# A change to a kernel

A Trainium2 kernel in raw Bass. Each change is traced through the code before it is run; then its result is given, and at the end why.

## The inputs

From the reference program:

~~~python
D_MODEL = 1024
BATCH = 1
SEQ = 512
DEPTH = 1
EPS = 1e-6
NEG = -1e30
A_HEADS = 8
A_KV_HEADS = 2
A_HEAD_DIM = 64
WINDOW = 128
BLOCK = 128
N_BUCKETS = 32
MAX_DISTANCE = 128
B_HEADS = 8
Q_LORA = 384
KV_LORA = 256
NOPE_DIM = 64
ROPE_DIM = 32
V_DIM = 64
ROPE_THETA = 10000.0
A_WIDTH = A_HEADS * A_HEAD_DIM
B_WIDTH = B_HEADS * V_DIM
MIX_WIDTH = A_WIDTH + B_WIDTH
IN_SPLITS = (A_WIDTH, A_KV_HEADS * A_HEAD_DIM, A_KV_HEADS * A_HEAD_DIM, Q_LORA, KV_LORA, ROPE_DIM)
IN_WIDTH = sum(IN_SPLITS)
N_EXPERTS = 16
EXPERT_FF = 1024
CAPACITY_FACTOR = 2
GRID_W = 64
CTX_LEN = 256
N_MIXERS = 2
A_HEADS_2 = 4
A_DK = 128
A_DV = 256
N_DIR = 2
CHUNK = 64
D_FF = 2816
A_PROJ = 2 * A_HEADS_2 * A_DK + A_HEADS_2 * A_DV + D_MODEL + 2 * N_DIR * A_HEADS_2
N_A = sum(1 for i in range(DEPTH) if i % N_MIXERS == 0)
N_B = DEPTH - N_A
_drawn_inputs = setup_inputs
def setup_inputs(seed=0):
    out = dict(first_inputs(seed))
    for name, value in second_inputs(seed + 1).items():
        if name != "x":
            out[name + "_2"] = value
    return out
def setup_inputs(seed=0):
    import zlib
    import numpy as np
    out = dict(_drawn_inputs(seed))
    spreads = {}
    factors = {'a_sink': 8.0,
     'b_mod_2': 3.183,
     'g_mix_2': 3.853,
     'g_ffn_2': 5.35,
     'a_head_gain_2': 8.0,
     'f_b_conv_2': 8.0}
    for name, (base, spread) in spreads.items():
        noise = np.random.default_rng([zlib.crc32(name.encode()), seed]).standard_normal(out[name].shape)
        drawn = base * np.exp(spread * noise) if base else spread * noise
        out[name] = __import__('jax').numpy.asarray(drawn.astype(out[name].dtype))
    for name, factor in factors.items():
        out[name] = (out[name] * factor).astype(out[name].dtype)
    return out
~~~

## The kernel

This version passes the check below. Parts that the changes do not touch are left out, as marked.

~~~python
from contextlib import ExitStack
import math
import numpy as np
import concourse.bass as bass
from concourse import mybir
F32 = mybir.dt.float32
F32R = mybir.dt.float32r
ALU = mybir.AluOpType
ACT = mybir.ActivationFunctionType
AX = mybir.AxisListType
P = 128
S = 512
D = 1024
NT = S // P
KD = D // P
HALF = 512
# ... lines 17 to 33 left out
SLOT = 2048
RINGN = 16
# ... lines 36 to 45 left out
SHARED = {
# ... lines 47 to 49 left out
    "pe_route": "pe_wo pe_h2T pe_lp pe_lg pe_affT pe_posT",
# ... lines 51 to 74 left out
    "act_ctx": "ssqc rscs xc hcT vc",
# ... lines 76 to 81 left out
class Marks:
# ... lines 83 to 90 left out
    def inc(self, name, key=0, by=1):
        shared = SEM_OF.get(name, name)
        self.count[shared] = self.count.get(shared, 0) + by
        self.here[name, key] = self.count[shared]
        return self.sem(name), by
    def at(self, name, key=0):
        return self.sem(name), self.value(name, key)
    def value(self, name, key):
        assert not self.known or (name, key) in self.known, (name, key)
# ... lines 100 to 123 left out
def program(nc, I, out, known):
# ... lines 125 to 129 left out
    with ctx:
        M = Marks(nc, ctx, known)
        inc, at = M.inc, M.at
        base = -(-nc.sbuf_base // 32) * 32
        SB = ctx.enter_context(nc.sbuf_tensor("sb", [P, WORDS], F32))
# ... lines 135 to 144 left out
        def sb(off, *shape):
            n = int(np.prod(shape))
            v = SB[:, off:off + n]
            if len(shape) == 2:
                return v.rearrange("p (a b) -> p a b", a=shape[0])
            if len(shape) == 3:
                return v.rearrange("p (a b c) -> p a b c", a=shape[0], b=shape[1])
            return v
        def view(v, *shape):
            return v.rearrange("p (a b) -> p a b", a=shape[0])
        def bank(b, n=HALF):
            return PS[:, b * HALF:b * HALF + n]
# ... lines 157 to 196 left out
        assert where[0] <= T16, where[0] - T16
        hot, outside, bvec = modrow[:, 0, :], modrow[:, 1, :], modrow[:, 2, :]
        w_in, w_in_lo, w_in_hi = (view(v[:, 0:KD * 1440], KD) for v in (RAW, R_LOW, R_MID))
        w_qb = sb(W_QB, 3, 768)
        w_kvb = sb(W_KVB, 2, 1024)
        w_o = view(place("raw_o", W_O, KD * D, F32)[:, :], KD)
        w_mod = [sb(o, 3072) for o in (0, 3072, 6144, W_O, W_O + 3072)]
        x_res = sb(XR, NT, D)
        xT_hi = [place(f"r_xhi{k}", T16 + k * S, S, F32R) for k in range(KD)]
        xT_lo = [place(f"r_xlo{k}", QKV + k * S, S, F32R) for k in range(KD)]
        junk = sb(QKV + 7168, D)
        zsq = sb(XR, NT, QKW)
        zqk = sb(Z, NT, QKW)
        zr = sb(Z + NT * QKW, NT, ZR)
        cqT = sb(Z, 5, S)
        qTa = sb(QKV, 4, S)
        kz = sb(QKV + 2048, 2, S)
        bias = sb(QKV + 4096, AH, 384)
        pA = sb(XR, 8, 384)
        ptA = sb(T16 + 2048, 4, 384)
        oT = view(place("x_ot", T16, KD * S, F32)[:, :], KD)
        wo_hi, wo_lo = view(R_LOW[:, 0:KD * D], KD), view(R_MID[:, 4096:4096 + KD * D], KD)
        oT_hi = [R_LOW[:, 8192 + k * S:8192 + (k + 1) * S] for k in range(4)] \
            + [place(f"r_oh{k}", o, S, F32R)[:, :] for k, o in enumerate((Z + 4096, Z + 4608, Z + 5120, SPARE))]
        oT_lo = [R_TOP[:, k * S:(k + 1) * S] for k in range(KD)]
        qb = sb(QKV, NT, 768)
        kb = sb(QKV + 3072, NT, 768)
        vb = sb(QKV + 6144, NT, 512)
        pB = [sb(o, S) for o in (SPARE, SPARE + S, SPARE + 2 * S, Z + 4096)]
        pT = [[sb(XR + 2048 * g + 1024 * e, NT, 256) for e in range(2)] for g in range(2)]
        sqB = [sb(XR + 2560, 1280), sb(XR + 1024, 1280)]
        rope_t = sb(XR, 4 * 128)
        qkT_hi, qkT_lo = ([[place(f"r_{part}{j}{h}", o + 1024 * n + 512 * j, S, F32R)[0:BW, :] for j in range(2)]
                           for h, o in enumerate((Z, Z + 2048, RING + 6 * SLOT, RING + 7 * SLOT))] for n, part in enumerate(("bh", "bl")))
        sqA = sb(9216, 2, 4, P)
        sumO = sb(10240, 2, S)
        sqG = sb(11264, 2, 256)
        rO = mxA[:, 0:8]
        h2 = sb(Z, NT, D)
        h2T = sb(QKV + 4096, 2, KD, P)
        g2row = sb(QKV + 6144, D)
        junk2 = sb(SPARE + 512, D)
        lpart = [sb(SPARE + 1536 + P * i, P) for i in range(2)]
        lsel = max8.rearrange("p a b -> p (a b)")
        wr_g = csil
        rows16 = sb(Z + 4096, 2, S)
        scan16, work = rows16[0:16, 0, :], rows16[0:16, 1, :]
        sel = sb(SPARE, S)[0:16, :]
# ... lines 245 to 250 stand in the diff
        h2lo = [place(f"r_h2lo{t}", Z + t * D, D, F32R) for t in range(NT)]
        xeT = sb(Z + 4096, 2, KD, CAP)
        YEHI, YE = QKV + 4096, QKV + 5120
        yehi = place("r_yehi", YEHI, D, F32R)
        yelo = place("r_yelo", YE, D, F32R)
        ye = sb(YE, D)
        xe = place("x_rows", YEHI, D, F32)
        actT = [sb(Z + 4096, 4, P), sb(Z + 5120, 4, P)]
        GT = place("r_gt", SPARE, S, F32R)
        sil = act = sb(SPARE + 512, S)
        onehot = view(place("r_onehot", SPARE + 1024, NT * P, F32R)[:, :], NT)
        MDX = MDV + 1
        vm = sb(12288, 6 * MH, MDX).rearrange("p (t h) c -> p t h c", h=MH)
        kTm = sb(18456, MH, S)
        qTm = sb(20504, MH, S)
        kr = sb(MODROW, MH, NT, MDK)
        krc = sb(SPARE, NCT, MH * MDK)
# ... lines 268 to 274 stand in the diff
        Mn_lo = place("r_mnl", QKV + 6656, S, F32R)[0:36, :]
        ident_r = place("r_id", QKV + 7680, 40, F32R)[0:36, :]
        refs = sb(QKV + 7936, 7, 36)[0:36, :, :]
        gates = sb(Z, 5, ALLN)
        osig = sb(Z, NT, D)
        xs = sb(T16, NT, D)
        ym = sb(T16, NT, D)
        decay = [sb(QKV + 4096, 2, S), sb(QKV, 2, S)]
        qs = [sb(QKV + 5120, 2, S), sb(QKV + 1024, 2, S)]
        kp = [sb(o, 2 * 5, MDK).rearrange("p (d t) c -> p d t c", d=2) for o in (Z + 4096, QKV + 2048)]
        def state_at(h, d, i):
            n = 4 * d + i
            if n == 7:
                return sb(SPARE + 1024 + MDX * (h % 2), MDX)
            return sb((22552, 8192)[h % 2] + MDX * n, MDX)
        ccol, floor = (v.rearrange("p (n d h) -> p n d h", n=NT, d=2) for v in (negA, sumA))
        smalls = st2.rearrange("p a t h -> p (a t h)")
        acol = smalls[:, 0:48].rearrange("p (t d h) -> p t d h", t=6, d=2)
        refcol = smalls[:, 48:80].rearrange("p (i d h) -> p i d h", i=4, d=2)
        gcolm = st.rearrange("p t c -> p (t c)")[:, 0:24].rearrange("p (i d h) -> p i d h", i=3, d=2)
        rM = mxA
        rsv = rs.rearrange("p (n h) -> p n h", h=MH)
        bmrow = sb(QKV + 7168, 2, HALF)
        GATE_AT = [(m // 4, m % 4, n) for n, m in enumerate((4, 5, 10, 11))]
        ga_b = sb(QKV, 2, D)
        gfin = sb(QKV + 2048, D)
        conv = view(CONV[:, :], 3, S)
        def b_unit(u):
            g, j = divmod(u, 4)
            return 2 * (g // 2) + j // 2, 2 * (g % 2) + j % 2
        def a_width(b):
            return (2 if b // 2 in (0, NT - 1) else 3) * P
        PROJ = [("k", 0), ("k", 1), ("q", 0), ("q", 1)] + [("v", j) for j in range(4)] + [("o", j) for j in range(4)]
        def p_raw(n):
            return RAW[:, n % 3 * 2048:(n % 3 + 1) * 2048]
        def p_lo(n):
            return R_LOW[:, n % 3 * 2048:(n % 3 + 1) * 2048]
        def p_hi(n):
            return R_LOW[:, 6144 + n % 3 * 2048:6144 + (n % 3 + 1) * 2048]
        def proj_end(n):
            kind, j = PROJ[n]
            if kind in "vo":
                return ("pe_" + kind, (j // 2, 5 if kind == "v" else 3)) if j % 2 else ("pe_" + kind + "h", j // 2)
            return {"k": ("pe_kc", (j, 1)), "q": ("pe_ql", 2 * j + 1)}[kind]
        hT_hi = [R_H[:, k * S:(k + 1) * S] for k in range(KD)]
        hT_lo, hT_x = ([place(f"r_h{n}{k}", T16 + k * S, S, dt)[:, :] for k in range(KD)] for n, dt in (("l", F32R), ("x", F32)))
        hcT_hi = [R_H[:, 4096 + k * CTXN:4096 + (k + 1) * CTXN] for k in range(KD)]
# ... lines 322 to 361 left out
        bank_of = {}
        EXPERT_ORDER = [("g", 0), ("u", 0), ("g", 1), ("u", 1), ("y", 0), ("y", 1)]
        @block.tensor
        def _(pe):
# ... lines 366 to 403 left out
            for half in range(2):
# ... lines 405 to 407 left out
                for k in range(KD):
# ... lines 409 to 421 left out
                    for i in range(6):
                        t, c, kk = (i // 3, i % 3, k) if half == 0 else (2 + k // 4, (6 * (k % 4) + i) // 8, (6 * k + i) % 8)
                        if kk == 0:
                            nb(("z", t, c), ("z_a" if c == 1 else "z_d", (t, c)))
                        tok, col = slice(t * P, (t + 1) * P), slice(c * ZCH, (c + 1) * ZCH)
                        mm = split_product(bank(bank_of["z", t, c], ZCH), xT_hi[kk][:, tok], xT_lo[kk][:, tok],
                                           w_in_hi[:, kk, col], w_in_lo[:, kk, col], kk == 0, kk == KD - 1)
                        if kk == KD - 1:
# ... lines 430 to 470 left out
            for b in range(8):
# ... lines 472 to 478 left out
                for i in range(4):
                    x = nb(("At", b, i), ("ptA_" + "da"[i % 2], (b, i)), banks=5)
                    pe.wait_ge(*at("Ap", (b, i)))
                    for kk in range(nk):
                        tr = pe.transpose(bank(x)[:, kk * P:(kk + 1) * P], pA[:, 4 * (b % 2) + i, kk * P:(kk + 1) * P], ident)
                    tr.then_inc(*inc("pe_At", (b, i)))
                x = nb(("Ao", b), ("oTa", b), banks=5)
                for i0 in (0, 2):
                    for i in (i0, i0 + 1):
                        pe.wait_ge(*at("ptA_" + "da"[i % 2], (b, i)))
                    for kk in range(nk):
                        for i in (i0, i0 + 1):
                            o = PS[64 * (i % 2):64 * (i % 2) + 64, x * HALF + (i // 2) * P:x * HALF + (i // 2 + 1) * P]
                            mm = pe.matmul(o, zr[:, lo + kk, g * AD:(g + 1) * AD], ptA[:, i, kk * P:(kk + 1) * P],
                                           start=(kk == 0), stop=(kk == nk - 1), skip_group_check=True)
# ... lines 494 to 552 left out
            def b_values(g):
                x = fixed(7, ("Bo", g), ("oTb", g))
                for kk in range(NT):
                    for e in range(2):
                        if kk == 0:
                            pe.wait_ge(*at("ptB", 4 * g + 2 * e + 1))
                        h = 2 * (g // 2) + e
                        mm = pe.matmul(PS[64 * e:64 * e + 64, x * HALF:x * HALF + 256], vb[:, kk, h * VD:(h + 1) * VD],
                                       pT[g % 2][e][:, kk, :], start=(kk == 0), stop=(kk == NT - 1), skip_group_check=True)
                mm.then_inc(*inc("pe_Bo", g))
            def out_squares(i):
                x = fixed(7 if i else 4, ("on", i), ("rO1", i))
                pe.wait_ge(*(at("sumG", 7) if i else at("sumA", 3)))
                for t in range(NT):
                    mm = pe.matmul(bank(x)[:, t:t + 1], sumO[:, i, t * P:(t + 1) * P], ones[:, 0:1], start=True, stop=True)
                mm.then_inc(*inc("pe_on", i))
# ... lines 569 to 571 left out
            out_squares(0)
            for u in range(3):
                b_scores(u)
            for u in range(32):
                if u < 29:
                    b_scores(u + 3)
                x = fixed(3 + u % 2, ("Bt", u), ("ptB", u))
                pe.wait_ge(*at("Bp", u))
                for kk in range(NT):
                    tr = pe.transpose(bank(x)[:, kk * P:(kk + 1) * P], pB[u % 4][:, kk * P:(kk + 1) * P], ident)
                tr.then_inc(*inc("pe_Bt", u))
                if u == 24:
                    turn_mod()
                if u % 8 in (0, 3) and u < 24:
                    b_heads(u // 8 * 2 + u % 8 // 3 + 2)
                if u % 4 == 1 and u > 4:
                    b_values(u // 4 - 1)
            b_values(7)
            def out_product(t, part, hfs=(0, 1)):
                for hf in hfs:
                    x = nb(("wo", t, part, hf), ("x1", (t, part, hf)), banks=7)
                    tok, col = slice(t * P, (t + 1) * P), slice(hf * HALF, (hf + 1) * HALF)
                    for k in range(4 * part, 4 * part + 4):
                        if t == 0 and hf == 0:
                            pe.wait_ge(*at("wol", k))
                            pe.wait_ge(*at("oTl", k))
                        mm = split_product(bank(x), oT_hi[k][:, tok], oT_lo[k][:, tok], wo_hi[:, k, col], wo_lo[:, k, col],
                                           k == 4 * part, k == 4 * part + 3)
                    mm.then_inc(*inc("pe_wo", (t, part, hf)))
            def turn_context(ks):
                for tt in range(NCT):
                    pe.wait_ge(*at("xc", tt))
                for k in ks:
                    if k % 2 == 0:
                        x = nb(("hcT", k // 2), ("hcT", k + 1), banks=7)
                    for tt in range(NCT):
                        o = k % 2 * CTXN + tt * P
                        tr = pe.transpose(bank(x)[:, o:o + P], xc[tt][:, k * P:(k + 1) * P], ident)
                    if k % 2:
                        tr.then_inc(*inc("pe_hcT", k // 2))
            def turn_affinities():
                x2 = nb("affT", ("affT", 0), banks=7)
                pe.wait_ge(*at("aff"))
                for t in range(NT):
                    tr = pe.transpose(PS[0:16, x2 * HALF + t * P:x2 * HALF + (t + 1) * P], aff[:, t, :], ident)
                tr.then_inc(*inc("pe_affT"))
            def context_values():
                pe.wait_ge(*at("w_vc"))
                for k in range(KD):
                    pe.wait_ge(*at("hcT", k))
# ... lines 622 to 628 stand in the diff
                        if k == KD - 1:
                            mm.then_inc(*inc("pe_vc", tt))
            def turn_rows(t, khs=(0, 1)):
                for kh in khs:
                    x = nb(("h2T", t, kh), ("h2T_" + "ad"[kh], t), banks=7)
                    pe.wait_ge(*at("x1", (t, 1, kh)))
                    for k in range(4):
                        tr = pe.transpose(bank(x)[:, k * P:(k + 1) * P], x_res[:, t, (4 * kh + k) * P:(4 * kh + k + 1) * P], ident)
                    tr.then_inc(*inc("pe_h2T", (t, kh)))
            def logit_parts(t):
                pe.wait_ge(*at("h2T_d", t))
                pe.wait_ge(*at("h2T_a", t))
                o = nb(("lp", t), ("lpe", t), banks=7) * HALF
                for k in range(KD):
                    j = k % 4
                    mm = pe.matmul(PS[32 * j:32 * j + 32, o:o + P], wr_g[:, k, :], h2T[:, t % 2, k, :],
                                   start=(k < 4), stop=(k >= 4), skip_group_check=True)
                mm.then_inc(*inc("pe_lp", t))
            def logit_sums(t):
                pe.wait_ge(*at("lpe", t))
# ... lines 649 to 658 stand in the diff
            out_product(1, 1)
            turn_rows(0)
            out_product(2, 1)
            turn_rows(1)
            logit_parts(0)
            out_product(3, 1, (0,))
            turn_rows(2)
            logit_parts(1)
            logit_sums(0)
            out_product(3, 1, (1,))
            logit_parts(2)
            logit_sums(1)
            turn_rows(3)
            logit_sums(2)
            turn_context(range(4))
            logit_parts(3)
            turn_context((4, 5))
            logit_sums(3)
            turn_context((6, 7))
            turn_affinities()
            context_values()
            def run_on(b, count):
                for _ in range(count):
                    pe.matmul(bank(b), h2hi[0][:, 0:P], h2hi[0][:, 0:HALF], start=True, stop=True)
            pe.wait_ge(*at("h2hi", 0))
            x = nb("posT", ("posT", 0), banks=7)
            run_on(x, 6)
            pe.wait_ge(*at("pos"))
            for t in range(NT):
                tr = pe.transpose(bank(x)[:, t * 16:(t + 1) * 16], posr.bitcast(F32)[:, t * P:(t + 1) * P], ident[0:16, 0:16])
            tr.then_inc(*inc("pe_posT"))
            run_on(nb("idle", ("posT", 0), banks=7), 5)
            def gather(i):
                pe.wait_ge(*at("x_onehot", i))
                for hf in range(2):
                    claim(6 + hf, ("x_xe_" + "da"[hf], i))
                    for t in range(NT):
                        if i == 0:
                            pe.wait_ge(*at("h2hi", t))
                            pe.wait_ge(*at("h2lo", t))
                        for part in (h2hi, h2lo):
                            mm = pe.matmul(bank(6 + hf), onehot[:, t, :], part[t][:, hf * HALF:(hf + 1) * HALF],
                                           start=(t == 0 and part is h2hi), stop=(t == NT - 1 and part is h2lo))
                    mm.then_inc(*inc("x_pe_xe", (i, hf)))
                claim(5, ("x_gcol", i))
                for t in range(NT):
                    mm = pe.matmul(bank(5, 16), onehot[:, t, :].bitcast(F32), aff[:, t, :], start=(t == 0), stop=(t == NT - 1))
                mm.then_inc(*inc("x_pe_g", i))
            def turn_xe(i):
                pe.wait_ge(*at("x_xe_d", i))
                pe.wait_ge(*at("x_xe_a", i))
                for j in range(2):
                    claim(6 + j, ("x_xT_" + "da"[j], i))
                    for q in range(4):
                        tr = pe.transpose(bank(6 + j)[:, q * P:(q + 1) * P], xe[:, 512 * j + q:512 * (j + 1):4], ident)
                    tr.then_inc(*inc("x_pe_xT", (i, j)))
            def turn_act(i, e):
                claim(3, ("x_aT", (i, e)))
                pe.wait_ge(*at("x_act", (i, e)))
                for fb in range(4):
                    tr = pe.transpose(bank(3)[:, fb * P:(fb + 1) * P], act[:, fb:512:4], ident)
                tr.then_inc(*inc("x_pe_aT", (i, e)))
            def scatter(i, n):
                t, hf = divmod(n, 2)
                if n == 0:
                    pe.wait_ge(*at("x_GT", i))
                if n < 2:
                    pe.wait_ge(*at("x_yhi", (i, n)))
                    pe.wait_ge(*at("x_ylo", (i, n)))
                b = claim(scatter_bank(i, n), ("x_add", (i, n)))
                pe.matmul(bank(b), GT[:, t * P:(t + 1) * P], yehi[:, hf * HALF:(hf + 1) * HALF], start=True, stop=False)
                pe.matmul(bank(b), GT[:, t * P:(t + 1) * P], yelo[:, hf * HALF:(hf + 1) * HALF],
                          start=False, stop=True).then_inc(*inc("x_pe_sc", (i, n)))
            def weights(i, n, b, lhsT, adds=None):
                for ch in range(4):
                    c = 24 * i + 4 * n + ch
                    if c % 2 == 0:
                        pe.wait_ge(*at(f"w_slot{c % RINGN // 2}", c))
                    for kk in range(2):
                        k = 2 * ch + kk
                        if c == NCHUNK - 1:
# ... lines 740 to 746 stand in the diff
                        scatter(i - 1, adds + ch)
            def tokens(e):
                return lambda k: xeT[:, e, k, :]
            def hidden(e):
                return lambda k: actT[e][:, k % 4, CAP * (k // 4):CAP * (k // 4) + CAP]
            gather(0)
            turn_xe(0)
            for i in range(PAIRS):
                pe.wait_ge(*at("x_xT_d", i))
                pe.wait_ge(*at("x_xT_a", i))
                weights(i, 0, claim(0, ("x_sil", (i, 0))), tokens(0))
                weights(i, 1, claim(1, ("x_act", (i, 0))), tokens(0), adds=0)
                weights(i, 2, claim(2, ("x_sil", (i, 1))), tokens(1), adds=4)
                turn_act(i, 0)
                claim(4, ("x_GT", i))
                pe.wait_ge(*at("x_selcur", i))
                pe.matmul(bank(4), selcur, posr, start=True, stop=True).then_inc(*inc("x_pe_posb", i))
                weights(i, 3, claim(0, ("x_act", (i, 1))), tokens(1))
                if i + 1 < PAIRS:
                    gather(i + 1)
                pe.wait_ge(*at("x_aT", (i, 0)))
                weights(i, 4, claim(1, ("x_ye_a", (i, 0)), ("x_ye_d", (i, 0))), hidden(0))
                turn_act(i, 1)
                if i + 1 < PAIRS:
                    turn_xe(i + 1)
                pe.wait_ge(*at("x_aT", (i, 1)))
                weights(i, 5, claim(2, ("x_ye_a", (i, 1)), ("x_ye_d", (i, 1))), hidden(1))
            pe.wait_ge(*at("x_GT", PAIRS - 1))
            claim(3, ("x_aT", (PAIRS - 1, 1)))
            for _ in range(9):
                pe.matmul(bank(3), GT[:, 0:P], GT[:, :], start=True, stop=True)
            owner[3] = ()
            for n in range(8):
                scatter(PAIRS - 1, n)
            turn[0] = 0
            lat = hT_hi, hT_lo, S
            con = hcT_hi, hcT_lo, CTXN
            def gate_parts(hi, lo, n, name):
                x = nb("p" + name, ("gp" + name[1], 0))
                for n_, h in enumerate((hi, lo)):
                    for k in range(KD):
                        mm = pe.matmul(PS[0:32, x * HALF:x * HALF + n], wg_both[:, k, :], h[k],
                                       start=(n_ == 0 and k == 0), stop=(n_ == 1 and k == KD - 1))
                mm.then_inc(*inc("pe_p" + name))
            def gate_sums(n, name):
                x = nb(name, (name, 0))
# ... lines 793 to 846 left out
            def m_columns():
# ... lines 848 to 851 left out
                for n, rows in enumerate(blocks):
                    tr = pe.transpose(bank(x)[:, n * 36:(n + 1) * 36], rows, ident[0:36, 0:36])
# ... lines 854 to 889 left out
            def wide_product(kind, j, tt, rows, t, parts):
# ... lines 891 to 893 left out
                hi, lo, c = rows[0], rows[1], slice(t * P, (t + 1) * P)
# ... lines 895 to 904 left out
            for m_, (kind, j) in enumerate(PROJ):
# ... lines 906 to 924 left out
                elif kind in "kq":
# ... lines 926 to 1062 left out
            for q, (kind, j) in enumerate(PIECES):
# ... lines 1064 to 1071 left out
                elif kind == "up":
# ... lines 1073 to 1080 left out
                elif j == 4:
# ... lines 1082 to 1100 left out
        def _(eng):
# ... lines 1102 to 1106 left out
            def rows(dst, r, name, n):
                eng.dma_start(dst[r:r + n, :], I[name].rearrange("a (r c) -> (a r) c", c=P)).then_inc(*inc("vec1_in", "last", 16))
            eng.dma_start(v1[C_LN1:C_LN1 + 8, :], I["ln1_g"].rearrange("a (r c) -> (a r) c", c=P)).then_inc(*inc("ln1_in", 0, 16))
            rows(v1, C_CQ, "cq_norm_g", 3)
            rows(v1, C_CKV, "ckv_norm_g", 2)
            rows(v1, C_OA, "out_a_g", 4)
            rows(v1, C_OB, "out_b_g", 4)
            rows(v1, C_GMIX, "g_mix_2", 8)
            rows(v1, C_GFFN, "g_ffn_2", 8)
            rows(v1, C_BMOD, "b_mod_2", 48)
            rows(v1, C_C, "c_2", 8)
# ... lines 1118 to 1318 left out
            def context_cols(ks):
                for k in ks:
                    eng.wait_ge(*at("pe_hcT", k // 2))
                    o = k % 2 * CTXN
                    act_(hcT[:, k, :], bank(bank_of["hcT", k // 2])[:, o:o + CTXN], ACT.Identity, scale=gsc[:, k:k + 1],
                         bias=mc[:, 1, k:k + 1]).then_inc(*inc("hcT", k))
            for t in range(NT):
# ... lines 1326 to 1345 left out
                if t == 0:
                    eng.wait_ge(*at("xc_in"))
                    for tt in range(NCT):
                        if tt:
                            eng.wait_ge(*at("ssqc", tt - 1))
                        act_(sb(SLOT_AT[7], D), xc[tt], ACT.Square, accum_out=ssq[:, 12 + tt:13 + tt]).then_inc(*inc("ssqc", tt))
# ... lines 1352 to 1362 left out
            for tt in range(NCT):
                eng.wait_ge(*at("pe_vc", tt))
                copy(vc[:, tt, :], bank(bank_of["vc", tt])).then_inc(*inc("vc", tt))
# ... lines 1366 to 1636 left out
        def _(eng):
# ... lines 1638 to 1838 left out
            mean_eps(rO[:, 0:4], bank(bank_of["on", 0], 4), HALF).then_inc(*inc("rO1", 0))
            def b_normalise(u):
                eng.wait_ge(*at("Be", u))
                ve.reciprocal(sumB[:, u:u + 1], sumB[:, u:u + 1]).then_inc(*inc("Brec", u))
                eng.wait_ge(*at("Brec", u))
                ve.tensor_scalar(pB[u % 4], pB[u % 4], sumB[:, u:u + 1], None, ALU.mult).then_inc(*inc("Bp", u))
            for u in range(3):
                b_max(u)
            b_normalise(0)
            for u in range(32):
                if u < 31:
                    b_normalise(u + 1)
                if u < 29:
                    b_max(u + 3)
                if u % 8 in (2, 5) and u < 24:
                    b_rest(u // 8 * 2 + u % 8 // 5 + 2)
                if u >= 16 and u % 4 == 0:
                    sum_b(u // 4 - 2)
                if u == 24:
                    mod_cols()
                if 9 <= u < 19 and u % 3 == 0:
                    wo_rest((u - 9) // 3)
                if u in (10, 13, 16, 19):
                    o_rest((u - 10) // 3)
            sum_b(6)
            sum_b(7)
            for k in range(4, KD):
                wo_rest(k)
                o_rest(k)
            eng.wait_ge(*at("pe_on", 1))
            mean_eps(rO[:, 4:8], bank(7, 4), HALF).then_inc(*inc("rO1", 1))
            eng.wait_ge(*at("rO2"))
            ve.reciprocal(rO, rO).then_inc(*inc("rO3"))
            eng.wait_ge(*at("rO3"))
            ve.tensor_reduce(lsel, ident.rearrange("p (j c) -> p c j", j=4)[:, 0:16, :], AX.X, ALU.add).then_inc(*inc("lsel"))
            eng.wait_ge(*at("x_again"))
            eng.wait_ge(*at("g2_in"))
            def rows_evac(t):
                eng.wait_ge(*at("pe_h2T", (t, 1)))
                if t >= 2:
                    eng.wait_ge(*at("pe_lp", t - 2))
                ve.tensor_copy(h2T[:, t % 2, 4:8, :], bank(bank_of["h2T", t, 1]).rearrange("p (k q) -> p k q", k=4)).then_inc(*inc("h2T_d", t))
            def h2_rest(t):
                eng.wait_ge(*at("h2hi", t))
                ve.tensor_tensor(h2lo[t][:, :], h2[:, t, :], h2hi[t][:, :].bitcast(F32), ALU.subtract).then_inc(*inc("h2lo", t))
            def x1_add(t, part, hf):
                o = x_res[:, t, hf * HALF:(hf + 1) * HALF]
                if part:
                    eng.wait_ge(*at("x1", (t, 0, hf)))
# ... lines 1888 to 1895 stand in the diff
                if t == 1:
                    eng.wait_ge(*at("ssqc", NCT - 1))
                    mean_eps(rs[:, 12:14], ssq[:, 12:14], D).then_inc(*inc("rsce"))
                for hf in range(2):
                    x1_add(t, 1, hf)
                    if hf == 0:
                        eng.wait_ge(*at("ssq2", (t, 0)))
                        mean_eps(rs[:, c], ssq[:, 4 + 2 * t:5 + 2 * t], D).then_inc(*inc("rs2h", t))
                        if t == NT - 1:
                            rows_evac(2)
                            h2_rest(2)
                if t in (1, 2):
                    rows_evac(t - 1)
                if t == 1:
                    eng.wait_ge(*at("rscs"))
                    ve.reciprocal(rs[:, 12:14], rs[:, 12:14]).then_inc(*inc("rsc"))
                eng.wait_ge(*at("rs2h", t))
                eng.wait_ge(*at("ssq2", (t, 1)))
                ve.scalar_tensor_tensor(rs[:, c], ssq[:, 5 + 2 * t:6 + 2 * t], 1.0 / D, rs[:, c], ALU.mult, ALU.add).then_inc(*inc("rs2e", t))
                if t == NT - 1:
                    rows_evac(3)
                eng.wait_ge(*at("rs2s", t))
                ve.reciprocal(rs[:, c], rs[:, c]).then_inc(*inc("rs2", t))
                eng.wait_ge(*at("rs2", t))
                for hf in range(2):
                    s_ = slice(hf * HALF, (hf + 1) * HALF)
                    ve.scalar_tensor_tensor(h2[:, t, s_], x_res[:, t, s_], rs[:, c], g2row[:, s_], ALU.mult, ALU.mult).then_inc(*inc("h2", (t, hf)))
                if t in (1, 2):
                    h2_rest(t - 1)
            eng.wait_ge(*at("pe_lg", 3))
            lgt = bank(7, 64).rearrange("p (t e) -> p t e", t=NT)
            ve.tensor_tensor(tmp64, lgt, rs[:, 4:8].unsqueeze(2).broadcast_to([P, NT, 16]), ALU.mult).then_inc(*inc("lgw"))
            eng.wait_ge(*at("lgw"))
            ve.tensor_reduce(sm4[:, 0:4], tmp64, AX.X, ALU.max).then_inc(*inc("lgx"))
            eng.wait_ge(*at("lgx"))
            ve.tensor_tensor(tmp64, tmp64, sm4[:, 0:4].unsqueeze(2).broadcast_to([P, NT, 16]), ALU.subtract).then_inc(*inc("lgm"))
            eng.wait_ge(*at("lge"))
            ve.tensor_reduce(sm4[:, 4:8], tmp64, AX.X, ALU.add).then_inc(*inc("lgs"))
            eng.wait_ge(*at("lgs"))
            ve.reciprocal(sm4[:, 4:8], sm4[:, 4:8]).then_inc(*inc("lgr"))
            eng.wait_ge(*at("lgr"))
            ve.tensor_tensor(aff, tmp64, sm4[:, 4:8].unsqueeze(2).broadcast_to([P, NT, 16]), ALU.mult).then_inc(*inc("aff"))
            eng.wait_ge(*at("affT"))
            for r in range(CAP // 8):
                if r:
                    eng.wait_ge(*at("topk", 2 * r - 1))
                ve.max(max8[0:16, r % 2, :], work).then_inc(*inc("topk", 2 * r))
# ... lines 1943 to 2092 left out
                ve.tensor_tensor_scan(TM, CC, CC, 0.0, ALU.max, ALU.max).then_inc(*inc("mm"))
                eng.wait_ge(*at("mm"))
                ve.tensor_tensor(BC, BC, TM, ALU.add).then_inc(*inc("bm"))
            def m_rows():
# ... lines 2097 to 2113 left out
                ve.tensor_copy(gates[bwd, 1, 0:S], gates[bwd, 4, CTXN:ALLN][:, ::-1]).then_inc(*inc("cn", "rows"))
                eng.wait_ge(*at("cn", "rows"))
# ... lines 2116 to 2336 left out
        def _(eng):
# ... lines 2338 to 2340 left out
            def rows(dst, r, name, n):
                eng.dma_start(dst[r:r + n, :], I[name].rearrange("a (r c) -> (a r) c", c=P)).then_inc(*inc("vec_in", "last", 16))
            eng.dma_start(v2[C_CONV:C_CONV + 66, :], I["f_w_conv_2"].rearrange("a k (r c) -> (a k r) c", c=P)).then_inc(*inc("vec_in", "last", 16))
            rows(v2, C_BCONV, "f_b_conv_2", NF)
            rows(v2, C_HG, "a_head_gain_2", 8)
            rows(v2, C_LN2, "ln2_g", 8)
# ... lines 2347 to 2368 left out
            eng.wait_ge(*at("hcT", KD - 1))
            eng.dma_start(hc_dram, hcT.rearrange("p k q -> p (k q)")).then_inc(*inc("hc_out", 0, 16))
            eng.wait_ge(*at("vc", NCT - 1))
            eng.dma_start(vc_dram, vc.rearrange("p t f -> p (t f)")).then_inc(*inc("vc_out", 0, 16))
# ... lines 2373 to 2417 left out
                eng.wait_ge(*at("ym", 12 + t))
                a = eng.tensor_tensor(v, v, osig[:, t, 3 * MDV:4 * MDV], ALU.mult)
            a.then_inc(*inc("yo"))
            for a in range(2):
                cols = slice(256 * a, 256 * a + 256)
                for k in range(0, KD, 2):
                    eng.wait_ge(*at("hh", (a, k)))
                    eng.tensor_tensor(hF_lo[k][:, cols], hF_x[k][:, cols], hF_hi[k][:, cols].bitcast(F32), ALU.subtract).then_inc(*inc("hl", (a, k)))
            for f in range(NF):
                eng.wait_ge(*at("gh", f))
                eng.tensor_tensor(g_lo(f), conv[:, f % 3, :], g_hi(f).bitcast(F32), ALU.subtract).then_inc(*inc("gl_lo", f))
        @block.sync
        def _(sp):
            sp.dma_start(SB[:, PERS:PERS + P + CAP + 1 + 128], I["const_a"]).then_inc(*inc("const_in", 0, 16))
            xv = I["x"].rearrange("a (t p) d -> p (a t) d", p=P)
            for t in range(NT):
                sp.dma_start(x_res[:, t, :], xv[:, t, :]).then_inc(*inc(f"x_in{t}", 0, 16))
            wv = I["w_in"].rearrange("a (k p) n -> p (a k) n", p=P)
            for j in range(5):
                k = slice(W_PART[j], W_PART[j + 1])
                sp.dma_start(w_in[:, k, :], wv[:, k, :]).then_inc(*inc(f"w_in{j}", 0, 16))
                if j == 1:
                    sp.dma_start(modrow[0:32, 0:2, :].rearrange("p a b -> p (a b)"), I["const_b"][0:32, :]).then_inc(*inc("hot_in", 0, 16))
                    sp.dma_start(relb[0:32, :], I["rel_bias"]).then_inc(*inc("relb_in", 0, 16))
            sp.wait_ge(*at("bvec_out"))
            sp.dma_start(bias, bass.AP(bvec_dram.tensor, P - 1, [[S - 1, P], [P * S, AH], [1, 384]])).then_inc(*inc("bias_in", 0, 16))
            wm = I["w_mod_2"].rearrange("a (k p) n -> p (a k) n", p=P)
            sp.wait_ge(*at("pe_z", (3, 2)))
            for m in range(16):
                if m == 14:
                    sp.dma_start(w_qb, I["w_qb"].rearrange("a (k p) n -> p (a k) n", p=P)).then_inc(*inc("w_qb", 0, 16))
                    sp.dma_start(w_kvb, I["w_kvb"].rearrange("a (k p) n -> p (a k) n", p=P)).then_inc(*inc("w_kvb", 0, 16))
                    sp.dma_start(wr, I["w_router"].rearrange("a (k p) n -> p (a k) n", p=P)).then_inc(*inc("wr_in", 0, 16))
                if m >= 5:
                    sp.wait_ge(*at("pe_mod", m - 5))
                sp.dma_start(w_mod[m % 5], wm[:, m // 2, (m % 2) * 3072:(m % 2 + 1) * 3072]).then_inc(*inc(f"w_mod{m % 5}", m, 16))
            sp.wait_ge(*at("pe_mod", 14))
            sp.dma_start(w_o, I["w_o"].rearrange("a (k p) n -> p (a k) n", p=P)).then_inc(*inc("w_o", 0, 16))
            experts = [I[n].rearrange("a e (c p j) f -> (a e) c p (j f)", p=P, j=4) for n in ("w_gate", "w_up", "w_down")]
            def expert_load(c, halves=None):
                kind, e = EXPERT_ORDER[c % 24 // 4]
                s = c % RINGN
                rows = experts["guy".index(kind)][c // 24 * 2 + e, c % 4 // 2]
                if RINGN <= c < 2 * RINGN or c == NCHUNK - 2:
                    for i in range(2):
                        sp.wait_ge(*at("x_used", c + i - RINGN))
# ... lines 2464 to 2475 stand in the diff
                        sp.dma_start(sb(RING_AT[s + i], SLOT), rows[:, i * SLOT:(i + 1) * SLOT]).then_inc(*inc(f"w_slot{s // 2}", c, 16))
            sp.wait_ge(*at("pe_Bo", 7))
            sp.dma_start(x_res, xv).then_inc(*inc("x_again", 0, 16))
            sp.dma_start(g2row, I["ln2_g"].broadcast_to([P, D])).then_inc(*inc("g2_in", 0, 16))
            for r, j4, i in GATE_AT:
                sp.dma_start(bmrow[32 * j4:32 * j4 + 1, r - 1, :], I["b_mod_2"][:, (4 * r + j4) * HALF:(4 * r + j4 + 1) * HALF]).then_inc(*inc("bmod_in", 0, 16))
            sp.wait_ge(*at("pe_on", 1))
            expert_load(10, (1,))
# ... lines 2484 to 2502 stand in the diff
            expert_load(4)
            sp.wait_ge(*at("pe_hcT", KD // 2 - 1))
            expert_load(12, (0,))
            sp.wait_ge(*at("pe_vc", "half"))
            expert_load(6, (0,))
            sp.wait_ge(*at("pe_vc", NCT - 1))
            expert_load(6, (1,))
            sp.wait_ge(*at("hc_out"))
            expert_load(12, (1,))
            for c in range(RINGN, NCHUNK, 2):
                expert_load(c)
            ow = I["a_w_out_2"].rearrange("a (k p) n -> p (a k) n", p=P)
            uw = I["f_w_up_2"].rearrange("a (k p) n -> p (a k) n", p=P)
            freed = {8: proj_end(11), 9: ("pe_w2", (0, 3)), 10: ("pe_w2", (1, 3))}
            for q in range(3, len(PIECES)):
                freed[8 + q] = piece_end(q - 3)
            def piece(n):
                dst = view(w_raw(n - 8), KD)
                if n in freed:
                    sp.wait_ge(*at(*freed[n]))
                if PIECES[n - 8][0] == "up":
                    lo = PIECES[n - 8][1] * 256
                    sp.dma_start(dst[:, :, 0:256], uw[:, :, lo:lo + 256]).then_inc(*inc(f"big{n % 3}", n, 16))
                    sp.dma_start(dst[:, :, 256:512], uw[:, :, FF + lo:FF + lo + 256]).then_inc(*inc(f"big{n % 3}", n, 16))
                else:
                    f0 = 4 * PIECES[n - 8][1]
                    nf = min(4, NF - f0)
                    sp.dma_start(view(w_raw(n - 8), 4)[:, 0:nf, :], dwn[:, f0:f0 + nf, :]).then_inc(*inc(f"big{n % 3}", n, 16))
            dwn = I["f_w_down_2"].rearrange("a (f p) n -> p (a f) n", p=P)
            for n, (kind, j) in enumerate(PROJ):
                sp.wait_ge(*(at(*proj_end(n - 3)) if n >= 3 else at("x_used", NCHUNK - 10 + n)))
                if n == 3:
                    for t in range(NCT):
                        sp.dma_start(vm[:, t, 0:2, 0:MDV], vc_dram[:, t * HALF:(t + 1) * HALF].rearrange("p (h c) -> p h c", h=2)).then_inc(*inc("vc_in", 0, 16))
                if kind in "kq":
                    lo = {"k": 512, "q": 0}[kind] + 256 * j
                    rows = view(p_raw(n), KD), aw[:, :, lo:lo + 256]
                else:
                    lo = {"v": 1024, "o": 2048}[kind] + HALF * (j // 2)
                    rows = view(p_raw(n), 4), aw[:, j % 2 * 4:j % 2 * 4 + 4, lo:lo + HALF]
                sp.dma_start(*rows).then_inc(*inc(f"proj{n % 3}", n, 16))
                if n == 1:
                    sp.wait_ge(*at("x_used", NCHUNK - 5))
                    for i in range(2):
                        sp.dma_start(hc_half[i][:, :], hc_dram[:, 4 * CTXN * i:4 * CTXN * (i + 1)]).then_inc(*inc("hc_in", 0, 16))
            sp.wait_ge(*at(*proj_end(11)))
# ... lines 2549 to 2585 left out
~~~

## The check

Each version is built for the chip and then run in the instruction-level simulator with its race detector on. The run must end, and the outputs must be finite and agree with the reference within bounds. A version can fail by a data race, a semaphore race, a deadlock, NaN or inf, wrong values, a read of memory that it has not written, or a refusal by the build. The simulator fills memory that was never written with NaN and refuses most reads of bytes that still belong to an earlier tile. The race detector takes semaphore waits and drains, with what follows from them, as order. Queue order serves between TensorE's matmuls and transposes, except in the row-tile case below; on another engine it does not order a compute instruction's write after an earlier compute instruction's read, whatever the distance. It also counts as data races, when nothing orders them, two engines on one PSUM bank and 32-partition quadrant, reads included; two matmuls from different row tiles of one tiling mode into one bank and quadrant; and two Pool instructions in which different Q7 cores both read or both write the same 16 partitions, the cores being counted from each operand's start partition. A wait on an engine's compute instruction covers its earlier compute instructions. Most reads of SBUF or PSUM bytes last written under another tensor's name are refused, padding included.

## Change 1, to the kernel above

~~~diff
--- before.py
+++ after.py
@@ -245,6 +245,16 @@
         SLOT_AT = [RING + SLOT * n for n in range(12)] + [T16, T16 + SLOT]
         RING_AT = SLOT_AT[10:14] + [MODROW, QKV + 6144] + SLOT_AT[0:10]
         ring = [sb(o, 2, D) for o in RING_AT]
+        BY_COLS = (0, 6, 8, 14)
+        def cols_place(s):
+            pair = s - s % 2
+            assert RING_AT[pair + 1] == RING_AT[pair] + SLOT
+            return sb(RING_AT[pair], 4, D)[:, :, s % 2 * HALF:(s % 2 + 1) * HALF]
+        def expert_cols(c, kk, hf):
+            s = c % RINGN
+            if c < 2 * RINGN and s - s % 2 in BY_COLS:
+                return cols_place(s)[:, 2 * kk + hf, :]
+            return ring[s][:, kk, hf * HALF:(hf + 1) * HALF]
         posr = place("r_posr", TABS, S, F32R)[0:16, :]
         selcur = place("r_selcur", SELCUR, P, F32R)[0:16, :]
         h2hi = [place(f"r_h2hi{t}", QKV + t * D, D, F32R) for t in range(NT)]
@@ -268,7 +278,7 @@
         xc = [sb(SLOT_AT[6], D), sb(SLOT_AT[6] + D, D)]
         hcT = sb(SLOT_AT[7], KD, CTXN)
         vc = sb(YE, NCT, HALF)
-        w_vc = sb(SLOT_AT[0], KD, HALF)
+        w_vc = [cols_place(6 + i) for i in range(2)]
         xn = sb(12288, NT, D)
         Mn = sb(QKV + 7168, S)[0:36, :]
         Mn_hi = place("r_mnh", QKV + 6144, S, F32R)[0:36, :]
@@ -622,7 +632,7 @@
                     for tt in range(NCT):
                         if k == 0:
                             nb(("vc", tt), ("vc", tt), banks=7)
-                        mm = pe.matmul(bank(bank_of["vc", tt]), hcT[:, k, tt * P:(tt + 1) * P], w_vc[:, k, :],
+                        mm = pe.matmul(bank(bank_of["vc", tt]), hcT[:, k, tt * P:(tt + 1) * P], w_vc[k // 4][:, k % 4, :],
                                        start=(k == 0), stop=(k == KD - 1))
                         if k == KD // 2 - 1 and tt == NCT - 1:
                             mm.then_inc(*inc("pe_vc", "half"))
@@ -649,10 +659,11 @@
                 o = 7 * HALF + 16 * t
                 pe.matmul(PS[:, o:o + 16], lpart[t % 2], lsel, start=True, stop=True).then_inc(*inc("pe_lg", t))
             pe.wait_ge(*at("wr_g"))
-            for t in range(NT):
-                out_product(t, 0)
-                if t == 0:
-                    out_squares(1)
+            for hf in range(2):
+                for t in range(NT):
+                    out_product(t, 0, (hf,))
+                    if (hf, t) == (0, 1):
+                        out_squares(1)
             claim(7, ("lgw", 0))
             pe.wait_ge(*at("lsel"))
             out_product(0, 1)
@@ -740,7 +751,7 @@
                             pe.wait_ge(*at(f"w_last{kk}"))
                         for hf in range(2):
                             mm = pe.matmul(PS[64 * hf:64 * hf + 64, b * HALF:(b + 1) * HALF], lhsT(k),
-                                           ring[c % RINGN][:, kk, hf * HALF:(hf + 1) * HALF],
+                                           expert_cols(c, kk, hf),
                                            start=(k == 0), stop=(k == KD - 1), skip_group_check=True)
                     mm.then_inc(*inc("x_used", c))
                     if adds is not None and i:
@@ -1888,8 +1899,8 @@
                 eng.wait_ge(*at("pe_wo", (t, part, hf)))
                 ve.scalar_tensor_tensor(o, bank(bank_of["wo", t, part, hf]), rO[:, 4 * part + t:4 * part + t + 1], o,
                                         ALU.mult, ALU.add).then_inc(*inc("x1", (t, part, hf)))
-            for t in range(NT):
-                for hf in range(2):
+            for hf in range(2):
+                for t in range(NT):
                     x1_add(t, 0, hf)
             for t in range(NT):
                 c = slice(4 + t, 5 + t)
@@ -2464,12 +2475,17 @@
                         if c == NCHUNK - 2 and i == 1:
                             for kk in range(2):
                                 sp.dma_start(sb(RING_AT[s + 1] + kk * D, D), rows[:, SLOT + kk * D:SLOT + (kk + 1) * D]).then_inc(*inc(f"w_last{kk}", 0, 16))
+                        elif c < 2 * RINGN and s in BY_COLS:
+                            sp.dma_start(cols_place(s + i), rows[:, i * SLOT:(i + 1) * SLOT].rearrange("p (a b) -> p a b", a=4)).then_inc(*inc(f"w_slot{s // 2}", c, 16))
                         else:
                             sp.dma_start(sb(RING_AT[s + i], SLOT), rows[:, i * SLOT:(i + 1) * SLOT]).then_inc(*inc(f"w_slot{s // 2}", c, 16))
                     return
                 if c >= RINGN:
                     sp.wait_ge(*at("x_used", c + 1 - RINGN))
-                if halves is None and RING_AT[s + 1] == RING_AT[s] + SLOT:
+                if c < RINGN and s in BY_COLS:
+                    for i in halves or (0, 1):
+                        sp.dma_start(cols_place(s + i), rows[:, i * SLOT:(i + 1) * SLOT].rearrange("p (a b) -> p a b", a=4)).then_inc(*inc(f"w_slot{s // 2}", c, 16))
+                elif halves is None and RING_AT[s + 1] == RING_AT[s] + SLOT:
                     sp.dma_start(sb(RING_AT[s], 2 * SLOT), rows).then_inc(*inc(f"w_slot{s // 2}", c, 16))
                 else:
                     for i in halves or (0, 1):
@@ -2484,19 +2500,21 @@
             for t in range(NCT):
                 sp.dma_start(xc[t], I["ctx_2"][0, t * P:(t + 1) * P, :]).then_inc(*inc("xc_in", 0, 16))
             aw = I["a_w_in_2"].rearrange("a (k p) n -> p (a k) n", p=P)
-            sp.wait_ge(*at("pe_wo", (3, 0, 1)))
-            sp.dma_start(w_vc, aw[:, :, 1024:1024 + HALF]).then_inc(*inc("w_vc", 0, 16))
+            for i in range(2):
+                sp.wait_ge(*at("pe_wo", (3, 0, i)))
+                sp.dma_start(w_vc[i], aw[:, 4 * i:4 * i + 4, 1024:1024 + HALF]).then_inc(*inc("w_vc", 0, 16))
+                expert_load(14, (i,))
             sp.dma_start(wg, I["a_w_in_2"].rearrange("a (k p) n -> p (a k) n", p=P)[:, :, 3072:3088]).then_inc(*inc("wg_in", 0, 16))
-            expert_load(14)
             expert_load(10, (0,))
             expert_load(2, (0,))
             sp.wait_ge(*at("gate_row"))
             for r, j4, i in GATE_AT:
                 sp.dma_start(gate_dram[i // 2:i // 2 + 1, (i % 2) * HALF:(i % 2 + 1) * HALF], modrow[32 * j4:32 * j4 + 1, r, :]).then_inc(*inc("gate_out", 0, 16))
-            sp.wait_ge(*at("pe_wo", (3, 1, 1)))
-            expert_load(0)
+            for i in range(2):
+                sp.wait_ge(*at("pe_wo", (3, 1, i)))
+                expert_load(0, (i,))
+                expert_load(8, (i,))
             expert_load(2, (1,))
-            expert_load(8)
             sp.wait_ge(*at("gate_out"))
             sp.wait_ge(*at("pe_lp", NT - 1))
             sp.wait_ge(*at("h2", (NT - 1, 1)))
~~~

### Trace

1. Hunks, in order.
 - a. Adds `BY_COLS`, `cols_place`, `expert_cols`: a column-half layout for ring pairs 0, 6, 8 and 14.
 - b. `w_vc` becomes two [P,4,512] views, `cols_place(6)` and `cols_place(7)`.
 - c. The `context_values` operand becomes `w_vc[k // 4][:, k % 4, :]`.
 - d. Part 0 of `out_product` runs hf outer and t inner; `out_squares(1)` moves to (hf,t)=(0,1).
 - e. `weights` reads `expert_cols(c, kk, hf)`.
 - f. The part 0 `x1_add` loop runs hf outer.
 - g. `expert_load` gets column-form DMAs for c<32 on those pairs; semaphores `w_slot0/3/4/7`.
 - h. The sync queue loads `w_vc` and chunks 14, 0 and 8 half by half, after `pe_wo (3,0,i)` and `pe_wo (3,1,i)`.

2. Hunk a, geometry. `RING_AT` has SLOT_AT[10..13] at 0..3, MODROW at 4, QKV+6144 at 5, and SLOT_AT[0..9] at 6..15. Pair 0 is RING+20480 and +22528; pair 6 is RING+0 and +2048; pair 8 is +4096 and +6144; pair 14 is +16384 and +18432. Each is contiguous, so the assert holds. `cols_place(s)` is rows 0..3 of 1024 words, columns 0..511 or 512..1023. The two halves of a pair are disjoint and cover its 4096 words. Space does not grow.

3. Does the reader find the element that was loaded? A chunk is 2048 words per partition; element (kk, hf, x) has index 1024kk+512hf+x. The load uses `rearrange("p (a b) -> p a b", a=4)`, so a=2kk+hf. The reader takes `[:, 2 * kk + hf, :]`. For kk=1, hf=0, a=2, words 1024..1535: the same as `ring[s][:,1,0:512]` held. The operand stays [128,512], unit step, F32, from `SB`, so its legality is unchanged.

4. Writer and reader must choose the same layout for every c. The reader's test is `c < 2 * RINGN and s - s % 2 in BY_COLS`.
 - c=0, 6, 8, 14 (below 16): `if c < RINGN and s in BY_COLS` gives column DMAs. `halves` of `(0,)` is truthy, so one half goes out; both halves are called for each pair.
 - c=16, 22, 24, 30: the early block applies and `elif c < 2 * RINGN and s in BY_COLS` gives column DMAs.
 - c=32 and above: linear on both sides.
 - c=NCHUNK-2: linear, through the `w_last` and `else` branches.
 - c=2, 4, 10, 12: not in the list, linear throughout.
 The choices agree.

5. Layout change at c=32: a linear slot covers both column halves of two rows, hence bytes of chunks 16 and 17. Could chunk 32 overwrite chunk 17 too soon? The last branch waits `x_used, c + 1 - RINGN` = 17 before its DMA, and matmuls finish in program order, so 16 is also done. Likewise 38 waits 23, 40 waits 25 and 46 waits 31. For c=16..31, half i waits `x_used, c + i - RINGN` and overwrites only chunk c+i-16's own columns. No overlap is unordered.

6. Semaphore counts. Chunk 0 formerly made one DMA (+16) on `w_slot0`; it now makes two (32). `inc` stores the running count under (name, key), so the last for key 0 is 32, and PE's wait takes that value. Chunk 16 brings 64, chunk 32 brings 80. Two DMAs in flight on one semaphore make an intermediate count meaningless, as the Trainium skill warns (DMA: Bandwidth & Descriptors), but PE waits only the full 32. Could later increments satisfy an earlier wait? Chunk 16's first DMA follows `x_used(0)`, which follows PE's wait for 32; chunk 32 follows `x_used(17)`, after the wait for 64. Neither can. `w_vc` likewise rises to 32 under key 0, as `xc_in` does with its two DMAs; PE waits `at("w_vc")`. Whether `SHARED` maps any of these names stands in left-out lines.

7. What do the column halves overwrite? `wo_hi` is `R_LOW[:, 0:8192]` and `wo_lo` is `R_MID[:, 4096:12288]`, rows of 1024 per k. The definitions of `R_LOW` and `R_MID` are left out. `p_hi` reaches R_LOW word 12288 and the `wo_lo` slice ends at R_MID word 12288; together these are 24576 words, twelve slots. On that layout wo_hi k0..3 is pair 6, wo_hi k4..7 pair 8, wo_lo k0..3 pair 14, wo_lo k4..7 pair 0. The former order (w_vc and 14 after part 0; 0 and 8 after part 1) fits exactly this, with rows aligned to the four rows of `cols_place`.

8. Is half 0 free when `pe_wo (3,0,0)` arrives? Part 0 runs (hf0: t0,t1,t2,t3), then (hf1: t0..t3). At (3,0,0) every read of columns 0..511 for k0..3 has been issued earlier on PE; matmuls complete in program order and the increment sits on the last matmul. So w_vc[0] and chunk 14 half 0 are safe while hf1 reads columns 512..1023. (3,0,1) then frees the rest. With the old t-outer order (3,0,0) would still follow all hf0 reads.

9. Part 1: the order is t0, t1, t2 with both halves, then (3,1,0), then (3,1,1). At (3,1,0) all hf0 reads of k4..7 are past; chunks 0 and 8 write half 0 only. Half 1 follows (3,1,1). Vector's `wo_rest` accesses precede through PE's `at("wol", k)` waits, executed at t==0, hf==0, still the first product of each part. Chunk 2 half 1 still follows (3,1,1); chunks 10 half 0 and 2 half 0 still follow (3,0,1), the last of part 0.

10. PSUM rotation. Part 0 has eight products on seven banks. The eighth, (3,0,1), reuses the bank of (0,0,0) and waits `x1 (0,0,0)`. Vector adds in the order (0,0),(1,0),(2,0),(3,0) for hf0, then hf1, matching PE. Part 1's first products wait for (1,0,0) and (2,0,0), in the same order. `bank_of` is keyed by (t, part, hf), so vector reads the right bank.

11. Deadlock through `out_squares(1)`? Vector starts `x1_add` only after `pe_on 1`, rO2 and rO3. PE issues two products, as before, then `out_squares(1)`, with no bank needing an x1 release until the eighth product. The two products need `wol` 0..3, produced before vector waits on `pe_on`. No cycle. The sync queue's new waits are increments PE makes without needing those loads; the first is `context_values`, after all of part 1.

12. w_vc reuse. w_vc[i] holds k 4i..4i+3 from `aw[:, 4*i:4*i+4, 1024:1536]`; for k=5, `w_vc[1][:, 1, :]` is row 5. `expert_load(6,(0,))` writes cols_place(6) after `pe_vc "half"`, when k0..3 is consumed for both tt; `(6,(1,))` writes cols_place(7) after `pe_vc NCT-1`. The free region matches what is overwritten. Both are written and read as `SB`, so names agree, and `aw` is defined before the new loop.

13. Part 1 additions to x_res wait on `x1 (t,0,hf)` by key, so hunk f breaks no read-modify-write. Sums per (t,hf) are unchanged.

14. No fault emerges. The riskiest new access is the half 0 DMA into live `wo_hi`/`wo_lo` rows while PE still reads half 1; `sp.wait_ge(*at("pe_wo", (3, 0, i)))` and its part 1 twin close it, given disjoint columns. The residue is the left-out placement of R_LOW and R_MID. The forecast is a pass.

Verdict before the run: it passes the check (chance of passing: 91 in 100).

### Result

The version passed the check. It also gave the right result on a Trainium2 chip.

## Why change 1 passed

A near version failed with a data race:

~~~text
RaceCondition: Single-core race (core 0)
WRITE(sb) without proper synchronization with prior op READ(sb) which is PE instruction #2467, but this WRITE is only synchronized with PE instructions through #2464. The current op is SDMA packets on HWDGE queue of SP (qSPDynamicHW) engines 0,1,2,3,4,5,6,7,8,9,10,11,12,13,14,15 (#169 on engine 0).
Prior Instruction I-3537 :  PE Matmult out=[dt.float32@ps_set+512:[[4096, 64], [1, 512]]] in=[dt.float32@sb_set+18432:[[53190, 128], [1, 512]], dt.float32@sb_set+41856:[[53190, 128], [1, 64]]] start_tensor_calc=False stop_tensor_calc=False tile_size=(128, 64) tile_position=(0, 0) 
[cut]
~~~

From that version to this one:

~~~diff
--- before.py
+++ after.py
@@ -2476,5 +2476,5 @@
                             for kk in range(2):
                                 sp.dma_start(sb(RING_AT[s + 1] + kk * D, D), rows[:, SLOT + kk * D:SLOT + (kk + 1) * D]).then_inc(*inc(f"w_last{kk}", 0, 16))
-                        elif s in BY_COLS:
+                        elif c < 2 * RINGN and s in BY_COLS:
                             sp.dma_start(cols_place(s + i), rows[:, i * SLOT:(i + 1) * SLOT].rearrange("p (a b) -> p a b", a=4)).then_inc(*inc(f"w_slot{s // 2}", c, 16))
                         else:
~~~

The easiest place to break was the late entry into the early block of `expert_load`. It opens for `RINGN <= c < 2 * RINGN or c == NCHUNK - 2`, and only the latter case has c above the column range. With 24 chunks per pair and two of 16 experts per pair, `NCHUNK` comes to 192 (inferred; not printed), so c is 190 and s is 14, a member of `BY_COLS`.

The passing line `elif c < 2 * RINGN and s in BY_COLS` sends half 0 of that chunk to the linear branch. It then covers only chunk 174's slot, which `x_used, c + i - RINGN` has released.

The near version's `elif s in BY_COLS` sent it to `cols_place(14)`: the first 512 columns of all four rows, two of which still hold linear chunk 175. The reader #2467 is likely chunk 175's first matmul. #2464 is then chunk 174's last, with two `scatter` matmuls between. Bank 1 and 64 output partitions fit `weights(i, 1, claim(1, ...` and hf=0. Offset 18432 is RING+16384+2048 if RING is 0, which is not printed.

The rule, from the check and the message: a DMA write needs waits or drains that order it after every earlier compute instruction's read of its bytes. `expert_cols` would also read chunk 190 linearly, so the values would be misplaced too (not run).

The trace in hindsight. The forecast was right. Step 4 decided it: "c=NCHUNK-2: linear, through the `w_last` and `else` branches" is the case the near version breaks. Step 5 tested overwriting for c=16..31 and for c from 32, but did not separately close chunk 190's early half, which waits only for chunk 174; the linear layout makes that enough. Step 7 rested on left-out definitions of `R_LOW` and `R_MID`, and step 6 on the left-out part of `SHARED`; the pass settles both doubts for this version.

To carry over. When a ring buffer switches between two layouts partway through, check every load that releases half a pair early, the special last chunk included: its layout must match its reader's and must cover only bytes whose old readers the wait includes.
